# A change to a kernel

A Trainium2 kernel in Tile. Each change is traced through the code before it is run; then its result is given, and at the end why.

## The inputs

From the reference program:

~~~python
D_MODEL = 2048
BATCH = 1
SEQ = 512
DEPTH = 1
MEM_LEN = 256
HEAD_DIM = 128
N_CONV_GROUPS = 4
CONV_W = N_CONV_GROUPS * HEAD_DIM
CONV_K = 31
N_FOX_HEADS = 8
FOX_W = N_FOX_HEADS * HEAD_DIM
N_MEM_HEADS = 4
MEM_W = N_MEM_HEADS * HEAD_DIM
MIX_W = CONV_W + FOX_W + MEM_W
Q_BLOCK = 128
EPS = 1e-6
FORGET_BIAS_INIT = 2.0
SPLITS = (
    CONV_W,
    2 * CONV_W,
    3 * CONV_W,
    3 * CONV_W + FOX_W,
    3 * CONV_W + 2 * FOX_W,
    3 * CONV_W + 3 * FOX_W,
    3 * CONV_W + 3 * FOX_W + N_FOX_HEADS,
    3 * CONV_W + 4 * FOX_W + N_FOX_HEADS,
    3 * CONV_W + 4 * FOX_W + N_FOX_HEADS + MEM_W,
)
D_IN = 3 * CONV_W + 4 * FOX_W + N_FOX_HEADS + 2 * MEM_W
kernel_name = "hybrid_conformer_fox_memory_layer"
_drawn_inputs = setup_inputs
def setup_inputs(seed: int = 0) -> dict:
    key = jax.random.key(seed)
    ks = jax.random.split(key, 16)
    n = jax.random.normal
    f32 = jnp.float32
    return {
        "x": n(ks[0], (BATCH, SEQ, D_MODEL), f32),
        "mem": n(ks[1], (BATCH, MEM_LEN, D_MODEL), f32),
        "norm_g": 1.0 + 0.05 * n(ks[2], (DEPTH, D_MODEL), f32),
        "mem_norm_g": 1.0 + 0.05 * n(ks[3], (DEPTH, D_MODEL), f32),
        "w_in": n(ks[4], (DEPTH, D_MODEL, D_IN), f32) * D_MODEL ** -0.5,
        "b_f": FORGET_BIAS_INIT + 0.1 * n(ks[5], (DEPTH, N_FOX_HEADS), f32),
        "conv_w": n(ks[6], (DEPTH, CONV_K, CONV_W), f32) * CONV_K ** -0.5,
        "conv_b": 0.02 * n(ks[7], (DEPTH, CONV_W), f32),
        "conv_ln_g": 1.0 + 0.05 * n(ks[8], (DEPTH, CONV_W), f32),
        "conv_ln_b": 0.02 * n(ks[9], (DEPTH, CONV_W), f32),
        "w_conv_pw": n(ks[10], (DEPTH, CONV_W, CONV_W), f32) * CONV_W ** -0.5,
        "w_mem_kv": n(ks[11], (DEPTH, D_MODEL, 2 * MEM_W), f32) * D_MODEL ** -0.5,
        "w_out": n(ks[12], (DEPTH, MIX_W, D_MODEL), f32) * MIX_W ** -0.5,
        "final_g": 1.0 + 0.05 * n(ks[13], (D_MODEL,), f32),
    }
def setup_inputs(seed=0):
    import zlib
    import numpy as np
    out = dict(_drawn_inputs(seed))
    spreads = {}
    factors = {'norm_g': 2.746,
     'mem_norm_g': 8.0,
     'b_f': 52.72,
     'conv_b': 7.977,
     'conv_ln_g': 5.575,
     'conv_ln_b': 36.416}
    for name, (base, spread) in spreads.items():
        noise = np.random.default_rng([zlib.crc32(name.encode()), seed]).standard_normal(out[name].shape)
        drawn = base * np.exp(spread * noise) if base else spread * noise
        out[name] = __import__('jax').numpy.asarray(drawn.astype(out[name].dtype))
    for name, factor in factors.items():
        out[name] = (out[name] * factor).astype(out[name].dtype)
    return out
~~~

## The kernel

This version passes the check below.

~~~python
import math
from collections import deque
from contextlib import ExitStack
import concourse.bass as bass
import concourse.tile as tile
from concourse import mybir
from concourse._compat import with_exitstack
from concourse.masks import make_identity
F32 = mybir.dt.float32
F32R = mybir.dt.float32r
BF16 = mybir.dt.bfloat16
AF = mybir.ActivationFunctionType
ALU = mybir.AluOpType
AX = mybir.AxisListType
P = 128
S = 512
D = 2048
KT = D // P
NT = S // P
M = 256
MT = M // P
CW = 512
FW = 1024
MW = 512
NH = 8
NM = 4
TAPS = 31
EPS = 1e-6
SC = P ** -0.5
MASKED = -3.0e38
WARM = 16
PLAIN = 1
C_A, C_B, C_G = 0, CW, 2 * CW
F_Q = 3 * CW
F_K = F_Q + FW
F_V = F_K + FW
F_F = F_V + FW
F_G = F_F + NH
M_Q = F_G + FW
M_G = M_Q + MW
@with_exitstack
def hybrid_layer_kernel(
    ctx: ExitStack,
    tc: tile.TileContext,
    x: bass.AP,
    mem: bass.AP,
    norm_g: bass.AP,
    mem_norm_g: bass.AP,
    w_in: bass.AP,
    b_f: bass.AP,
    conv_w: bass.AP,
    conv_b: bass.AP,
    conv_ln_g: bass.AP,
    conv_ln_b: bass.AP,
    w_conv_pw: bass.AP,
    w_mem_kv: bass.AP,
    w_out: bass.AP,
    final_g: bass.AP,
    out: bass.AP,
):
    nc = tc.nc
    x, mem, out = x[0], mem[0], out[0]
    w_in, w_mem_kv, w_out, w_pw = w_in[0], w_mem_kv[0], w_out[0], w_conv_pw[0]
    const = ctx.enter_context(tc.tile_pool(name="const", bufs=1))
    wp = ctx.enter_context(tc.tile_pool(name="wp", bufs=2))
    dr = ctx.enter_context(tc.tile_pool(name="dr", bufs=1, space=bass.MemoryType.DRAM))
    yd = [dr.tile([P, S], F32, name=f"yd{k}") for k in range(KT)]
    ps_pj = ctx.enter_context(tc.tile_pool(name="ps_pj", bufs=5, space=bass.MemoryType.PSUM))
    ps_at = ctx.enter_context(tc.tile_pool(name="ps_at", bufs=3, space=bass.MemoryType.PSUM))
    uid = [0]
    def nm(s):
        uid[0] += 1
        return f"{s}_{uid[0]}"
    def pj(shape=(P, S)):
        return ps_pj.tile(list(shape), F32, tag="pj", name=nm("pj"))
    def at(shape=(P, S)):
        return ps_at.tile(list(shape), F32, tag="at", name=nm("at"))
    def split(hi, lo, src, scale=None):
        if scale is None:
            nc.scalar.copy(hi, src)
            nc.vector.tensor_tensor(lo, src, hi.bitcast(F32), ALU.subtract)
        else:
            nc.scalar.activation(hi, src, AF.Identity, scale=scale)
            nc.vector.scalar_tensor_tensor(
                lo, src, scale, hi.bitcast(F32), ALU.mult, ALU.subtract
            )
    def mm3(o, a, b, start, stop):
        (ah, al), (bh, bl) = a, b
        nc.tensor.matmul(o, ah, bh, start=start, stop=False)
        nc.tensor.matmul(o, ah, bl, start=False, stop=False)
        nc.tensor.matmul(o, al, bh, start=False, stop=stop)
    bg = deque()
    def background(n):
        for _ in range(min(n, len(bg))):
            bg.popleft()()
    def raw_tile(n, c):
        return wp.tile([P, n, c], F32, tag="raw", name=nm("raw"), bufs=6)
    def operand(src, out=None):
        if out is None:
            out = tuple(
                wp.tile(list(src.shape), F32R, tag=t, name=nm(t), bufs=3) for t in ("whi", "wlo")
            )
        split(*out, src)
        return out
    def weights(src, n, c, raw=None, hold=None):
        half = n // 2
        src = src.rearrange("(k p) f -> p k f", p=P)
        parts = []
        for j in range(2):
            rows = slice(j * half, (j + 1) * half)
            r = raw_tile(half, c) if raw is None else raw[:, rows, :]
            nc.sync.dma_start(out=r, in_=src[:, rows, :])
            parts.append(operand(r, tuple(t[:, rows, :] for t in hold) if hold else None))
        return lambda k: tuple(t[:, k % half, :] for t in parts[k // half])
    ident = const.tile([P, P], F32, name="ident")
    make_identity(nc, ident)
    mean_r = const.tile([P, P], F32R, name="mean_r")
    half_neg = const.tile([P, 1], F32, name="half_neg")
    nc.vector.memset(half_neg, -0.5)
    NROW = 2 * KT + 3 * (CW // P)
    cols = const.tile([P, NROW], F32, name="cols")
    cwt = const.tile([P, CW // P, TAPS], F32, name="cwt")
    bf_t = const.tile([NH, 1], F32, name="bf_t")
    ccol = const.tile([P, NT, NH], F32, name="ccol")
    LO = 32
    c_parts = const.tile([LO + NH, S], F32R, name="c_parts")
    nc.vector.memset(c_parts.bitcast(F32), 0.0)
    sel = const.tile([LO + NH, NH], F32R, name="sel")
    nc.vector.memset(sel.bitcast(F32), 0.0)
    for r in (0, LO):
        nc.vector.tensor_copy(sel[r : r + NH, :], ident[r : r + NH, r : r + NH])
    hpool = ctx.enter_context(ExitStack())
    ht = hpool.enter_context(tc.tile_pool(name="ht", bufs=1, side="right"))
    hs_ = [tuple(ht.tile([P, 2, S], F32R, name=f"h{w}{g}") for w in "hl") for g in range(KT // 2)]
    h_hi = [hs_[k // 2][0][:, k % 2, :] for k in range(KT)]
    h_lo = [hs_[k // 2][1][:, k % 2, :] for k in range(KT)]
    mpool = ctx.enter_context(ExitStack())
    mkv = mpool.enter_context(tc.tile_pool(name="mkv", bufs=1, side="right"))
    mk = [mkv.tile([P, NM, M], F32R, name=f"mk{i}") for i in range(2)]
    mv = [mkv.tile([P, MT, MW], F32R, name=f"mv{i}") for i in range(2)]
    with tc.tile_pool(name="start", bufs=1) as st:
        m_hi = [st.tile([P, M], F32R, name=f"mh{k}") for k in range(KT)]
        m_lo = [st.tile([P, M], F32R, name=f"ml{k}") for k in range(KT)]
        mean_f = st.tile([P, P], F32, name="mean_f")
        nc.vector.memset(mean_f, 1.0 / CW)
        nc.vector.tensor_copy(mean_r, mean_f)
        mgain = st.tile([KT, P], F32, name="mgain")
        nc.sync.dma_start(out=mgain, in_=mem_norm_g[0].rearrange("(k p) -> k p", p=P))
        pt = at((P, P))
        for _ in range(WARM):
            nc.tensor.transpose(pt, ident, ident)
        def load_small():
            small = st.tile([NROW - KT, P], F32, name="small")
            r = 0
            for src in (norm_g[0], conv_b[0], conv_ln_g[0], conv_ln_b[0]):
                k = src.shape[0] // P
                nc.gpsimd.dma_start(out=small[r : r + k, :], in_=src.rearrange("(k p) -> k p", p=P))
                r += k
            cwr = st.tile([TAPS, CW], F32, name="cwr")
            nc.gpsimd.dma_start(out=cwr, in_=conv_w[0])
            nc.gpsimd.dma_start(out=bf_t, in_=b_f.rearrange("o h -> h o"))
            return small, cwr
        mrow = [st.tile([P, D], F32, tag="rows", name=f"mr{t}", bufs=4) for t in range(MT)]
        xrows = []
        def load_x(t):
            xrows.append(st.tile([P, D], F32, tag="rows", name=f"xr{t}", bufs=4))
            nc.sync.dma_start(out=xrows[t], in_=x[t * P : (t + 1) * P, :])
        def sum_squares(rs, xt):
            junk = st.tile([P, D], BF16, tag="junk", name=nm("junk"), bufs=1)
            nc.scalar.activation(junk, xt, AF.Square, accum_out=rs)
        def rstd(rs):
            nc.vector.tensor_scalar(rs, rs, 1.0 / D, EPS, ALU.mult, ALU.add)
            nc.gpsimd.tensor_tensor(
                rs, rs, half_neg[:, 0:1].to_broadcast(list(rs.shape)), ALU.pow
            )
        def norm_x(t):
            rs = st.tile([P, 1], F32, tag="rs", name=nm("rs"), bufs=4)
            sum_squares(rs, xrows[t])
            rstd(rs)
            nc.vector.tensor_scalar(xrows[t], xrows[t], rs, None, ALU.mult)
        QC = D // 4
        os_ = [pj() for _ in range(MT)]
        wvs = []
        for q in range(4):
            qs = slice(q * QC, (q + 1) * QC)
            for t in range(MT):
                nc.sync.dma_start(out=mrow[t][:, qs], in_=mem[t * P : (t + 1) * P, qs])
            raw = None
            if q >= 2:
                raw = st.tile([P, D], F32, tag="rows", name=f"rv{q}", bufs=4)
                raw = raw.rearrange("p (k f) -> p k f", f=MW)
            wvs.append(weights(w_mem_kv[q * QC : (q + 1) * QC, MW : 2 * MW], 4, MW, raw))
            if q == 0:
                small, cwr = load_small()
                pt = at((P, KT))
                nc.tensor.transpose(pt, mgain, ident[:KT, :KT])
                nc.vector.tensor_copy(cols[:, :KT], pt)
            for k in range(4 * q, 4 * q + 4):
                pt = at((P, M))
                for t in range(MT):
                    nc.tensor.transpose(
                        pt[:, t * P : (t + 1) * P], mrow[t][:, k * P : (k + 1) * P], ident
                    )
                split(m_hi[k], m_lo[k], pt, scale=cols[:, k : k + 1])
            for kk in range(4):
                k = 4 * q + kk
                for t in range(MT):
                    sl = slice(t * P, (t + 1) * P)
                    mm3(os_[t], (m_hi[k][:, sl], m_lo[k][:, sl]), wvs[q](kk), k == 0, k == KT - 1)
        rsm = st.tile([P, MT], F32, name="rsm")
        for t in range(MT):
            sum_squares(rsm[:, t : t + 1], mrow[t])
        rstd(rsm)
        diag = st.tile([P, MT, P], F32, name="diag")
        for t in range(MT):
            nc.vector.tensor_scalar(diag[:, t, :], ident, rsm[:, t : t + 1], None, ALU.mult)
            split(mv[0][:, t, :], mv[1][:, t, :], os_[t], scale=rsm[:, t : t + 1])
        ones = st.tile([P, P], F32, name="ones")
        nc.vector.memset(ones, 1.0)
        rbc = st.tile([P, M], F32, name="rbc")
        pt = at((P, NROW - KT))
        nc.tensor.transpose(pt, small, ident[: NROW - KT, : NROW - KT])
        nc.vector.tensor_copy(cols[:, KT:], pt)
        def x_column(k):
            pt = (at, pj)[k % 2]()
            for t in range(NT):
                nc.tensor.transpose(
                    pt[:, t * P : (t + 1) * P], xrows[t][:, k * P : (k + 1) * P], ident
                )
            split(h_hi[k], h_lo[k], pt, scale=cols[:, KT + k : KT + k + 1])
        for h in range(NM):
            wk = weights(w_mem_kv[:, h * P : (h + 1) * P], KT, P)
            load_x(h)
            norm_x(h)
            o = pj((P, M))
            for k in range(KT):
                mm3(o, wk(k), (m_hi[k], m_lo[k]), k == 0, k == KT - 1)
                if h == NM - 1:
                    x_column(k)
            if h == 0:
                pt = at((P, M))
                for t in range(MT):
                    nc.tensor.matmul(
                        pt[:, t * P : (t + 1) * P], ones, diag[:, t, :], start=True, stop=True
                    )
                nc.vector.tensor_copy(rbc, pt)
            kt = st.tile([P, M], F32, tag="kt", name=nm("kt"), bufs=1)
            nc.vector.tensor_tensor(kt, o, rbc, ALU.mult)
            split(mk[0][:, h, :], mk[1][:, h, :], kt)
        pt = at((P, (CW // P) * TAPS))
        for c in range(CW // P):
            nc.tensor.transpose(
                pt[:, c * TAPS : (c + 1) * TAPS], cwr[:, c * P : (c + 1) * P], ident[:TAPS, :TAPS]
            )
        nc.vector.tensor_copy(cwt.rearrange("p c j -> p (c j)"), pt)
    conv_b_c = lambda c: cols[:, 2 * KT + c : 2 * KT + c + 1]
    ln_g_c = lambda c: cols[:, 2 * KT + 4 + c : 2 * KT + 5 + c]
    ln_b_c = lambda c: cols[:, 2 * KT + 8 + c : 2 * KT + 9 + c]
    def project(f0, per=0):
        w = weights(w_in[:, f0 : f0 + P], KT, P)
        o = pj()
        for k in range(KT):
            mm3(o, w(k), (h_hi[k], h_lo[k]), k == 0, k == KT - 1)
        background(per)
        return o
    def silu_of(pool, o, tag, bufs):
        sg = pool.tile([P, S], F32, tag=tag, name=nm(tag), bufs=bufs)
        nc.scalar.activation(sg, o, AF.Sigmoid)
        nc.vector.tensor_tensor(sg, o, sg, ALU.mult)
        return sg
    NC = CW // P
    PAD = TAPS - 1
    with tc.tile_pool(name="conv", bufs=1, reuse_waits="tile") as cp:
        cs = [tuple(cp.tile([P, S], F32R, name=f"cs{w}{c}") for w in "hl") for c in range(NC)]
        acc = [cp.tile([P, S], F32, tag=f"acc{c}", name=f"acc{c}") for c in range(NC)]
        def taps_of(c, up):
            a = acc[c]
            def first():
                nc.vector.tensor_scalar(
                    a, up[:, 0:S], cwt[:, c, 0:1], conv_b_c(c), ALU.mult, ALU.add
                )
            def tap(j):
                return lambda: nc.vector.scalar_tensor_tensor(
                    a, up[:, j : j + S], cwt[:, c, j : j + 1], a, ALU.mult, ALU.add
                )
            bg.append(first)
            bg.extend(tap(j) for j in range(1, TAPS))
        def conv_in(c):
            oa = project(C_A + c * P, 6)
            ob = project(C_B + c * P, 6)
            up = cp.tile([P, PAD + S], F32, tag="up", name=nm("up"), bufs=3)
            nc.gpsimd.memset(up[:, 0:PAD], 0.0)
            sg = cp.tile([P, S], F32, tag="sgb", name=nm("sgb"), bufs=2)
            nc.scalar.activation(sg, ob, AF.Sigmoid)
            nc.vector.tensor_tensor(up[:, PAD:], oa, sg, ALU.mult)
            taps_of(c, up)
        def mem_query(ma, h):
            o = project(M_Q + h * P, 7)
            qh = ma.tile([P, S], F32R, tag="qh", name=nm("qh"), bufs=1)
            ql = ma.tile([P, S], F32R, tag="ql", name=nm("ql"), bufs=1)
            split(qh, ql, o)
            return qh, ql
        def mem_probs(ma, h, q):
            qh, ql = q
            pr = []
            for i2 in range(2):
                sp = at((P, 2, M))
                for j in range(2):
                    sl = slice((2 * i2 + j) * P, (2 * i2 + j + 1) * P)
                    mm3(sp[:, j, :], (qh[:, sl], ql[:, sl]), (mk[0][:, h, :], mk[1][:, h, :]), True, True)
                ng = ma.tile([P, 2], F32, tag="ng", name=nm("ng"), bufs=4)
                nc.vector.tensor_reduce(ng, sp, AX.X, ALU.max, negate=True)
                nc.vector.tensor_scalar(ng, ng, SC, None, ALU.mult)
                pp = ma.tile([P, 2, M], F32, tag="pp", name=nm("pp"), bufs=2)
                sm = ma.tile([P, 2], F32, tag="sm", name=nm("sm"), bufs=4)
                for j in range(2):
                    nc.scalar.activation(
                        pp[:, j, :], sp[:, j, :], AF.Exp,
                        bias=ng[:, j : j + 1], scale=SC, accum_out=sm[:, j : j + 1],
                    )
                nc.vector.reciprocal(sm, sm)
                for j in range(2):
                    nc.vector.tensor_scalar(pp[:, j, :], pp[:, j, :], sm[:, j : j + 1], None, ALU.mult)
                pr.append(pp)
            return pr
        def mem_attend(ma, h, pr, gate):
            pts = []
            for mt in range(MT):
                tp = at()
                for i in range(NT):
                    nc.tensor.transpose(
                        tp[:, i * P : (i + 1) * P], pr[i // 2][:, i % 2, mt * P : (mt + 1) * P], ident
                    )
                th = ma.tile([P, S], F32R, tag="th", name=nm("th"), bufs=2)
                tl = ma.tile([P, S], F32R, tag="tl", name=nm("tl"), bufs=2)
                split(th, tl, tp)
                pts.append((th, tl))
            ov = at()
            for mt in range(MT):
                hs = slice(h * P, (h + 1) * P)
                mm3(ov, (mv[0][:, mt, hs], mv[1][:, mt, hs]), pts[mt], mt == 0, mt == MT - 1)
            nc.vector.tensor_tensor(gate, ov, gate, ALU.mult)
            nc.gpsimd.dma_start(out=yd[12 + h], in_=gate)
        fgs = {}
        def forget_logits(fg):
            wf = fg.tile([P, KT, NH], F32, name="wf")
            nc.gpsimd.dma_start(
                out=wf, in_=w_in[:, F_F : F_F + NH].rearrange("(k p) f -> p k f", p=P)
            )
            wfs = fg.tile([P, KT, P], F32R, name="wfs")
            nc.gpsimd.memset(wfs.bitcast(F32), 0.0)
            split(wfs[:, :, 0:NH], wfs[:, :, NH : 2 * NH], wf)
            fo = pj()
            for k in range(KT):
                nc.tensor.matmul(fo, wfs[:, k, :], h_hi[k], start=k == 0, stop=False)
                nc.tensor.matmul(fo, wfs[:, k, :], h_lo[k], start=False, stop=k == KT - 1)
            f2 = fg.tile([2 * NH, S], F32, name="f2")
            nc.vector.tensor_copy(f2, fo[: 2 * NH, :])
            fl = fg.tile([NH, S], F32, name="fl")
            nc.gpsimd.dma_start(out=fl, in_=f2[NH : 2 * NH, :])
            fgs.update(f2=f2, fl=fl)
        def log_sigmoid(fg):
            z, e = fgs["f2"][:NH, :], fgs["fl"]
            nc.vector.tensor_tensor(z, z, e, ALU.add)
            nc.vector.tensor_scalar(z, z, bf_t, None, ALU.add)
            nc.vector.scalar_tensor_tensor(e, z, -1.0, z, ALU.mult, ALU.max)
            nc.scalar.activation(e, e, AF.Exp, scale=-1.0)
            u = fg.tile([NH, S], F32, name="u")
            nc.vector.tensor_scalar(u, e, 1.0, None, ALU.add)
            lu = fg.tile([NH, S], F32, name="lu")
            nc.scalar.activation(lu, u, AF.Ln)
            nc.vector.scalar_tensor_tensor(e, u, -1.0, e, ALU.add, ALU.subtract)
            nc.vector.reciprocal(u, u)
            nc.vector.tensor_tensor(e, e, u, ALU.mult)
            nc.vector.tensor_tensor(lu, lu, e, ALU.subtract)
            HALF = S // 2
            cs = [fg.tile([NH, HALF + S], F32, name=f"cs{i}") for i in range(2)]
            for t in cs:
                nc.vector.memset(t[:, :HALF], 0.0)
            nc.vector.scalar_tensor_tensor(cs[0][:, HALF:], z, 0.0, lu, ALU.min, ALU.subtract)
            cur, step = 0, 1
            def double(a, b, step):
                return lambda: nc.vector.tensor_tensor(
                    b[:, HALF:], a[:, HALF:], a[:, HALF - step : HALF - step + S], ALU.add
                )
            adds = []
            while step < S:
                adds.append(double(cs[cur], cs[1 - cur], step))
                cur, step = 1 - cur, 2 * step
            c = cs[cur][:, HALF:]
            adds.append(lambda: split(c_parts[:NH], c_parts[LO:], c))
            fgs["c"] = c
            for f in reversed(adds):
                bg.appendleft(f)
        def forget_columns():
            c = fgs["c"]
            pc = at((P, NT * NH))
            for i in range(NT):
                nc.tensor.transpose(
                    pc[:, i * NH : (i + 1) * NH], c[:, i * P : (i + 1) * P], ident[:NH, :NH]
                )
            nc.vector.tensor_copy(ccol.rearrange("p i h -> p (i h)"), pc)
        conv_in(0)
        with tc.tile_pool(name="fg", bufs=1, reuse_waits="tile") as fg:
            forget_logits(fg)
            conv_in(1)
            log_sigmoid(fg)
            conv_in(2)
            forget_columns()
        conv_in(3)
        with tc.tile_pool(name="matt", bufs=1, reuse_waits="tile") as ma:
            gates = []
            def conv_gate(c):
                tag, bufs = ("sgb", 2) if c < 2 else (f"acc{c}", 1)
                gates.append(silu_of(cp, project(C_G + c * P), tag, bufs))
            def spare():
                return cp.tile([P, PAD + S], F32, tag="up", name=nm("up"), bufs=3)[:, :S]
            def over_channels(total):
                hi, lo = cs[0]
                split(hi, lo, total)
                m = pj()
                nc.tensor.matmul(m, mean_r, hi, start=True, stop=False)
                nc.tensor.matmul(m, mean_r, lo, start=False, stop=True)
                return m
            def centre():
                total = spare()
                nc.vector.tensor_tensor(total, acc[0], acc[1], ALU.add)
                for c in range(2, NC):
                    nc.vector.tensor_tensor(total, total, acc[c], ALU.add)
                mu = over_channels(total)
                for c in range(NC):
                    nc.vector.tensor_tensor(acc[c], acc[c], mu, ALU.subtract)
            def normalise():
                total, sq = spare(), spare()
                nc.vector.tensor_tensor(total, acc[0], acc[0], ALU.mult)
                for c in range(1, NC):
                    nc.vector.tensor_tensor(sq, acc[c], acc[c], ALU.mult)
                    nc.vector.tensor_tensor(total, total, sq, ALU.add)
                var = over_channels(total)
                ve, rs = spare(), spare()
                nc.vector.tensor_scalar(ve, var, EPS, None, ALU.add)
                nc.scalar.activation(rs, ve, AF.Ln)
                nc.scalar.activation(rs, rs, AF.Exp, scale=-0.5)
                nc.vector.tensor_tensor(ve, ve, rs, ALU.mult)
                nc.vector.scalar_tensor_tensor(ve, ve, -0.5, rs, ALU.mult, ALU.mult)
                nc.vector.scalar_tensor_tensor(rs, ve, 1.5, rs, ALU.add, ALU.mult)
                for c in range(NC):
                    nc.vector.tensor_tensor(acc[c], acc[c], rs, ALU.mult)
                for c in range(NC):
                    a = acc[c]
                    sg = spare()
                    nc.scalar.activation(sg, a, AF.Sigmoid, bias=ln_b_c(c), scale=ln_g_c(c))
                    nc.vector.tensor_scalar(a, a, ln_g_c(c), ln_b_c(c), ALU.mult, ALU.add)
                    nc.vector.tensor_tensor(a, a, sg, ALU.mult)
                    split(*cs[c], a)
            pending = None
            for h in range(NM):
                q = mem_query(ma, h)
                if pending:
                    mem_attend(ma, *pending)
                if h == NM - 1:
                    background(len(bg))
                    centre()
                gate = silu_of(ma, project(M_G + h * P, 8), "mgate", 2)
                if h == NM - 1:
                    normalise()
                pending = (h, mem_probs(ma, h, q), gate)
            conv_gate(0)
            mem_attend(ma, *pending)
        mpool.close()
        spool = hpool.enter_context(
            tc.tile_pool(name="sums", bufs=1, side="right", reuse_waits="tile")
        )
        sums = [
            [tuple(spool.tile([P, 2, M], F32R, name=f"s{i}{w}{g}") for w in "hl") for g in range(4)]
            for i in range(3)
        ]
        def quarter(g, feature, token):
            sl = slice(token * M, (token + 1) * M)
            return tuple(t[:, :, sl] for t in hs_[g + 4 * feature])
        tpool = ctx.enter_context(ExitStack())
        stmp = tpool.enter_context(tc.tile_pool(name="stmp", bufs=1, reuse_waits="tile"))
        def tmp(tag):
            return stmp.tile([P, 2, M], F32, tag=tag, name=nm(tag), bufs=1)
        def whole(out, parts):
            hi, lo = parts
            nc.vector.tensor_tensor(out, hi.bitcast(F32), lo.bitcast(F32), ALU.add)
        def first_sums(g):
            t1, t2, t3 = tmp("t1"), tmp("t2"), tmp("t3")
            whole(t1, quarter(g, 0, 1))
            whole(t2, quarter(g, 1, 1))
            nc.vector.tensor_tensor(t2, t1, t2, ALU.add)
            split(*sums[0][g], t2)
            whole(t3, quarter(g, 0, 0))
            nc.vector.tensor_tensor(t1, t3, t1, ALU.subtract)
            split(*sums[2][g], t1)
            nc.vector.tensor_tensor(t2, t2, t3, ALU.subtract)
            split(*sums[1][g], t2)
        def last_sum(g, t1, t2):
            whole(t1, quarter(g, 1, 0))
            whole(t2, sums[1][g])
            nc.vector.tensor_tensor(t1, t1, t2, ALU.subtract)
            split(*quarter(g, 0, 1), t1)
        for c in range(1, NC):
            conv_gate(c)
            if c < 3:
                first_sums(2 * c - 2)
                first_sums(2 * c - 1)
        os_ = [pj() for _ in range(NC)]
        wpw = weights(w_pw, NC, CW)
        for k in range(NC):
            wh, wl = wpw(k)
            for c in range(NC):
                cs_ = slice(c * P, (c + 1) * P)
                mm3(os_[c], (wh[:, cs_], wl[:, cs_]), cs[k], k == 0, k == NC - 1)
        for c in range(NC):
            nc.vector.tensor_tensor(gates[c], os_[c], gates[c], ALU.mult)
            nc.gpsimd.dma_start(out=yd[c], in_=gates[c])
        tpool.close()
    with tc.tile_pool(name="fox", bufs=1, reuse_waits="tile") as fx:
        pth = [fx.tile([P, max(S - j * P, M)], F32R, name=f"pth{j}") for j in range(NT)]
        ptl = [fx.tile([P, max(S - j * P, M)], F32R, name=f"ptl{j}") for j in range(NT)]
        nc.vector.memset(pth[NT - 1][:, 0:P].bitcast(F32), 0.0)
        nc.vector.memset(ptl[NT - 1][:, 0:P].bitcast(F32), 0.0)
        a11 = [quarter(g, 0, 0) for g in range(4)]
        a12 = [quarter(g, 1, 0) for g in range(4)]
        a22 = [quarter(g, 1, 1) for g in range(4)]
        s4 = [quarter(g, 0, 1) for g in range(4)]
        s1, s2, s3 = sums
        def plus(o, p, q):
            with tc.high_priority():
                nc.vector.tensor_tensor(o, p, q, ALU.add)
        def less(o, p, q):
            nc.vector.tensor_tensor(o, p, q, ALU.subtract)
        def kept(src, tag):
            t = fx.tile([P, M], F32, tag=tag, name=nm(tag), bufs=2)
            with tc.high_priority():
                nc.scalar.copy(t, src)
            return t
        def pair(fa, fb):
            HK = KT // 2
            def load(f0, half):
                r = raw_tile(HK, P)
                rows = slice(half * HK * P, (half + 1) * HK * P)
                nc.sync.dma_start(
                    out=r, in_=w_in[rows, f0 : f0 + P].rearrange("(k p) f -> p k f", p=P)
                )
                return r
            def product(o, w, a, start=False):
                wh, wl = operand(w)
                for k in range(HK):
                    ah, al = (t[:, k % 2, :] for t in a[k // 2])
                    for i, (p, q) in enumerate(((wh, ah), (wh, al), (wl, ah))):
                        nc.tensor.matmul(
                            o, p[:, k, :], q, start=start and k == 0 and i == 0,
                            stop=k == HK - 1 and i == 2, skip_group_check=True,
                        )
            b11, b12, b22, b21 = load(fa, 0), load(fb, 0), load(fb, 1), load(fa, 1)
            x1, zo, x2 = (pj((P, M)) for _ in range(3))
            product(x1, b11, a11, start=True)
            yield
            p1 = kept(x1, "p1")
            less(b11, b12, b11)
            product(zo, b11, s1, start=True)
            p5 = kept(zo, "p5")
            less(b11, b22, b11)
            product(x2, b11, s2, start=True)
            plus(x2, x2, p1)
            u2 = kept(x2, "u2")
            product(x1, b21, a12)
            product(zo, b22, s4)
            less(b12, b22, b12)
            product(x2, b12, s3)
            col = fx.tile([P, S], F32, tag="col", name=nm("col"), bufs=2)
            plus(col[:, M:], x2, p5)
            plus(col[:, :M], zo, u2)
            less(b21, b21, b11)
            yield
            product(x2, b21, a22)
            yield (x1, x2), col
        def parts(tag):
            return tuple(fx.tile([P, S], F32R, tag=tag + w, name=nm(tag)) for w in "hl")
        def halves(t):
            return [t[:, :M], t[:, M:]]
        def queries_keys(xs, col):
            q, k = parts("fq"), parts("fk")
            split(*k, col)
            for x_, hi, lo in zip(xs, halves(q[0]), halves(q[1])):
                split(hi, lo, x_)
            return q, k
        def gate_values(xs, col):
            gate = fx.tile([P, S], F32, tag="fgate", name=nm("fgate"), bufs=2)
            for x_, g in zip(xs, halves(gate)):
                nc.scalar.activation(g, x_, AF.Sigmoid)
                nc.vector.tensor_tensor(g, x_, g, ALU.mult)
            vp = at()
            for j in range(NT):
                sl = slice(j * P, (j + 1) * P)
                nc.tensor.transpose(vp[:, sl], col[:, sl], ident)
            v = tuple(fx.tile([P, NT, P], F32R, tag=t, name=nm(t)) for t in ("vh", "vl"))
            split(*v, vp.rearrange("p (j d) -> p j d", d=P))
            return gate, v
        def probs(h, q, k):
            cb = at()
            nc.tensor.matmul(cb, sel[:, h : h + 1].to_broadcast([LO + NH, P]), c_parts, start=True, stop=True)
            res = []
            for i in range(NT):
                n = (i + 1) * P
                sl = slice(i * P, n)
                b = fx.tile([P, n], F32, tag=f"b{i}", name=nm("b"))
                nc.scalar.activation(b, cb[:, :n], AF.Identity, scale=-1.0, bias=ccol[:, i, h : h + 1])
                nc.gpsimd.affine_select(
                    out=b[:, sl], in_=b[:, sl], pattern=[[-1, P]], compare_op=ALU.is_ge,
                    fill=MASKED, base=0, channel_multiplier=1,
                )
                w = max(n, M)
                sp = at((P, w))
                mm3(sp, (q[0][:, sl], q[1][:, sl]), (k[0][:, :w], k[1][:, :w]), True, True)
                nc.vector.scalar_tensor_tensor(b, sp[:, :n], SC, b, ALU.mult, ALU.add)
                ng = fx.tile([P, 1], F32, tag="ng", name=nm("ng"), bufs=4)
                nc.vector.tensor_reduce(ng, b, AX.X, ALU.max, negate=True)
                sm = fx.tile([P, 1], F32, tag="sm", name=nm("sm"), bufs=4)
                nc.scalar.activation(b, b, AF.Exp, bias=ng, accum_out=sm)
                nc.vector.reciprocal(sm, sm)
                nc.vector.tensor_scalar(b, b, sm, None, ALU.mult)
                res.append(b)
            return res
        def attend(h, v, pr, gate):
            vh, vl = v
            ov = at()
            for j in range(NT):
                n = S - j * P
                tp = at((P, n))
                for i in range(j, NT):
                    nc.tensor.transpose(
                        tp[:, (i - j) * P : (i - j + 1) * P], pr[i][:, j * P : (j + 1) * P], ident
                    )
                w = max(n, M)
                split(pth[j][:, w - n :], ptl[j][:, w - n :], tp)
            for j in range(NT):
                w = max(S - j * P, M)
                mm3(
                    ov[:, S - w :], (vh[:, j, :], vl[:, j, :]), (pth[j], ptl[j]),
                    j == 0, j == NT - 1,
                )
            nc.vector.tensor_tensor(gate, ov, gate, ALU.mult)
            nc.gpsimd.dma_start(out=yd[4 + h], in_=gate)
        pr = {}
        def after_qk(h):
            return lambda xs, col: pr.update({h: probs(h, *queries_keys(xs, col))})
        def after_gv(h):
            def f(xs, col):
                gate, v = gate_values(xs, col)
                attend(h, v, pr.pop(h), gate)
            return f
        def plain_pair(fa, fb):
            oa, ob = project(fa), project(fb)
            yield
            col = fx.tile([P, S], F32, tag="col", name=nm("col"), bufs=2)
            nc.scalar.copy(col, ob)
            yield
            yield halves(oa), col
        work = []
        for h in range(NH):
            work.append((F_Q + h * P, F_K + h * P, after_qk(h)))
            work.append((F_G + h * P, F_V + h * P, after_gv(h)))
        before = None
        for i, (fa, fb, then) in enumerate(work + [(None, None, None)]):
            if fa is not None:
                steps = (plain_pair if i < PLAIN else pair)(fa, fb)
                next(steps)
            if i == PLAIN - 1:
                for g in range(4):
                    t1, t2 = (
                        fx.tile([P, 2, M], F32, tag="col", name=nm("t"), bufs=2) for _ in range(2)
                    )
                    last_sum(g, t1, t2)
            if before:
                before[1](*next(before[0]))
            if fa is not None:
                next(steps)
                before = (steps, then)
    hpool.close()
    with tc.tile_pool(name="outp", bufs=1, side="right", reuse_waits="tile") as op:
        order = [0, 1, 2, 3, 12, 13, 14, 15, 4, 5, 6, 7, 8, 9, 10, 11]
        ys = {}
        def parts_of(ks):
            for k in ks:
                ys[k] = tuple(op.tile([P, S], F32R, name=f"y{w}{k}") for w in "hl")
        parts_of(order[:8])
        res = [op.tile([P, D], F32, name=f"res{t}") for t in range(NT)]
        first = True
        for k in order:
            yf = op.tile([P, S], F32, tag="yf", name=nm("yf"), bufs=8)
            if k == order[8]:
                parts_of(order[8:])
            nc.sync.dma_start(out=yf, in_=yd[k])
            split(*ys[k], yf)
        gb = op.tile([P, D], F32, name="gb")
        def residual():
            for t in range(NT):
                nc.sync.dma_start(out=res[t], in_=x[t * P : (t + 1) * P, :])
            nc.sync.dma_start(out=gb, in_=final_g[None, :].to_broadcast([P, D]))
        sst = [op.tile([P, 5], F32, name=f"sst{t}") for t in range(NT)]
        NB = D // S
        for n in range(NB):
            cs_ = slice(n * S, (n + 1) * S)
            final = n == NB - 1
            os_ = [pj() for _ in range(NT)] if n % 2 == 0 else [pj()] + [at() for _ in range(NT - 1)]
            def chunk(q, hold=None):
                k0 = order[4 * q]
                return weights(w_out[k0 * P : (k0 + 4) * P, cs_], 4, S, hold=hold)
            def product(t, q, kk, w):
                yh, yl = ys[order[4 * q] + kk]
                sl = slice(t * P, (t + 1) * P)
                mm3(os_[t], (yh[:, sl], yl[:, sl]), w(kk), q == 0 and kk == 0, q == 3 and kk == 3)
            for q in range(2 if final else 4):
                w = chunk(q)
                for kk in range(4):
                    for t in range(NT):
                        product(t, q, kk, w)
                if n == 0 and q == 1:
                    residual()
            if final:
                held = [op.tile([P, 4, S], F32R, name=nm("held")) for _ in range(2)]
                ws = [chunk(2), chunk(3, held)]
            for t in range(NT):
                if final:
                    for q in (2, 3):
                        for kk in range(4):
                            product(t, q, kk, ws[q - 2])
                rt = res[t][:, cs_]
                nc.vector.tensor_tensor(rt, rt, os_[t], ALU.add)
                junk = op.tile([P, S], F32, tag="junk2", name=nm("junk2"), bufs=2)
                nc.scalar.activation(junk, rt, AF.Square, accum_out=sst[t][:, n : n + 1])
                if not final:
                    nc.vector.tensor_tensor(rt, rt, gb[:, cs_], ALU.mult)
                    if n == NB - 2:
                        nc.vector.tensor_reduce(sst[t][:, NB : NB + 1], sst[t][:, : NB - 1], AX.X, ALU.add)
                        nc.vector.tensor_scalar(
                            sst[t][:, NB : NB + 1], sst[t][:, NB : NB + 1], EPS * D, None, ALU.add
                        )
                    continue
                rs = op.tile([P, 1], F32, tag="frs", name=nm("frs"), bufs=4)
                nc.vector.tensor_scalar(
                    rs, sst[t][:, n : n + 1], sst[t][:, NB : NB + 1], 1.0 / D, ALU.add, ALU.mult
                )
                nc.gpsimd.tensor_tensor(rs, rs, half_neg, ALU.pow)
                nc.vector.tensor_tensor(rt, rt, gb[:, cs_], ALU.mult)
                for part in range(NB):
                    ps = slice(part * S, (part + 1) * S)
                    if part % 2 == 0:
                        nc.vector.tensor_scalar(res[t][:, ps], res[t][:, ps], rs, None, ALU.mult)
                    else:
                        nc.scalar.activation(res[t][:, ps], res[t][:, ps], AF.Copy, scale=rs)
                    nc.sync.dma_start(out=out[t * P : (t + 1) * P, ps], in_=res[t][:, ps])
_INS = [
    'x', 'mem', 'norm_g', 'mem_norm_g', 'w_in', 'b_f', 'conv_w', 'conv_b', 'conv_ln_g',
    'conv_ln_b', 'w_conv_pw', 'w_mem_kv', 'w_out', 'final_g',
]
_OUTS = [((1, S, D), 'float32')]
def kernel(**inputs):
    import numpy as _np
    import concourse.bacc as _bacc
    import concourse.tile as _tile
    from concourse import mybir as _mybir
    from concourse.bass_utils import run_bass_kernel_spmd as _run
    nc = _bacc.Bacc("TRN2", target_bir_lowering=False, num_devices=1)
    arrays, args = {}, []
    for name in _INS:
        a = _np.ascontiguousarray(inputs[name])
        arrays[f"in_{name}_dram"] = a
        args.append(nc.dram_tensor(f"in_{name}_dram", a.shape, _mybir.dt.from_np(a.dtype), kind="ExternalInput").ap())
    for i, (shape, dtype) in enumerate(_OUTS):
        dt = _mybir.dt.from_np(_np.dtype(dtype))
        args.append(nc.dram_tensor(f"out_{i}_dram", shape, dt, kind="ExternalOutput").ap())
    with _tile.TileContext(nc, schedule_with_timeline_sim=True) as tc:
        hybrid_layer_kernel(tc, *args)
    r = _run(nc, [arrays], core_ids=[0])
    return r.results[0]["out_0_dram"]
~~~

## The check

Each version is built for the chip and then run in the instruction-level simulator with its race detector on. The run must end, and the outputs must be finite and agree with the reference within bounds. A version can fail by a data race, a semaphore race, a deadlock, NaN or inf, wrong values, a read of memory that it has not written, or a refusal by the build. The simulator fills memory that was never written with NaN and refuses most reads of bytes that still belong to an earlier tile. Tile gives a tile its slot at its first write; tiles of one tag take their slots in the order in which the code first writes them, while other ready work may be reordered; a deadlock over slots is found when the kernel is built.

## Change 1, to the kernel above

~~~diff
--- before.py
+++ after.py
@@ -129,9 +129,11 @@
     nc.vector.memset(sel.bitcast(F32), 0.0)
     for r in (0, LO):
         nc.vector.tensor_copy(sel[r : r + NH, :], ident[r : r + NH, r : r + NH])
-    hpool = ctx.enter_context(ExitStack())
-    ht = hpool.enter_context(tc.tile_pool(name="ht", bufs=1, side="right"))
-    hs_ = [tuple(ht.tile([P, 2, S], F32R, name=f"h{w}{g}") for w in "hl") for g in range(KT // 2)]
+    ht = ctx.enter_context(tc.tile_pool(name="ht", bufs=1, side="right", reuse_waits="tile"))
+    hs_ = [
+        tuple(ht.tile([P, 2, S], F32R, tag=f"h{w}{g}", name=f"h{w}{g}") for w in "hl")
+        for g in range(KT // 2)
+    ]
     h_hi = [hs_[k // 2][0][:, k % 2, :] for k in range(KT)]
     h_lo = [hs_[k // 2][1][:, k % 2, :] for k in range(KT)]
     mpool = ctx.enter_context(ExitStack())
@@ -468,11 +470,11 @@
             conv_gate(0)
             mem_attend(ma, *pending)
         mpool.close()
-        spool = hpool.enter_context(
+        spool = ctx.enter_context(
             tc.tile_pool(name="sums", bufs=1, side="right", reuse_waits="tile")
         )
         sums = [
-            [tuple(spool.tile([P, 2, M], F32R, name=f"s{i}{w}{g}") for w in "hl") for g in range(4)]
+            [tuple(spool.tile([P, 2, M], F32R, tag=f"s{i}{w}{g}", name=f"s{i}{w}{g}") for w in "hl") for g in range(4)]
             for i in range(3)
         ]
         def quarter(g, feature, token):
@@ -517,6 +519,43 @@
             nc.vector.tensor_tensor(gates[c], os_[c], gates[c], ALU.mult)
             nc.gpsimd.dma_start(out=yd[c], in_=gates[c])
         tpool.close()
+    order = [0, 1, 2, 3, 12, 13, 14, 15, 4, 5, 6, 7, 8, 9, 10, 11]
+    NB = D // S
+    ys = {}
+    ahead = deque()
+    chunks = deque((n, q) for n in range(NB) for q in range(4))
+    def queued(dst, src):
+        tc.keep_in_program_order(nc.sync.dma_start(out=dst, in_=src))
+    def room_h(w, g):
+        return ht.tile([P, 2, S], F32R, tag=f"h{w}{g}", name=nm("rh"))
+    def room_s(i, w, g, dt=F32R):
+        return spool.tile([P, S], dt, tag=f"s{i}{w}{g}", name=nm("rs"))
+    def y_parts(k):
+        i = order.index(k)
+        if i < 8:
+            ys[k] = tuple(room_s(1 + i // 4, w, i % 4) for w in "hl")
+        else:
+            t = room_h("hl"[i % 2], (i - 8) // 2)
+            ys[k] = (t[:, 0, :], t[:, 1, :])
+        return ys[k]
+    def load_ys(ks):
+        for i, k in enumerate(ks):
+            yf = room_s(0, "hl"[i % 2], i % 8 // 2, F32)
+            queued(yf, yd[k])
+            split(*y_parts(k), yf)
+    def load_chunk():
+        if not chunks:
+            return
+        n, q = chunks.popleft()
+        for j in range(2):
+            r = raw_tile(2, S)
+            k0 = order[4 * q] + 2 * j
+            src = w_out[k0 * P : (k0 + 2) * P, n * S : (n + 1) * S]
+            queued(r, src.rearrange("(k p) f -> p k f", p=P))
+            ahead.append(r)
+    def chunk(hold=(None, None)):
+        parts = [operand(ahead.popleft(), hold[j]) for j in range(2)]
+        return lambda k: tuple(t[:, k % 2, :] for t in parts[k // 2])
     with tc.tile_pool(name="fox", bufs=1, reuse_waits="tile") as fx:
         pth = [fx.tile([P, max(S - j * P, M)], F32R, name=f"pth{j}") for j in range(NT)]
         ptl = [fx.tile([P, max(S - j * P, M)], F32R, name=f"ptl{j}") for j in range(NT)]
@@ -644,7 +683,10 @@
                     j == 0, j == NT - 1,
                 )
             nc.vector.tensor_tensor(gate, ov, gate, ALU.mult)
-            nc.gpsimd.dma_start(out=yd[4 + h], in_=gate)
+            if h < NH - 1:
+                nc.gpsimd.dma_start(out=yd[4 + h], in_=gate)
+            else:
+                split(*y_parts(4 + h), gate)
         pr = {}
         def after_qk(h):
             return lambda xs, col: pr.update({h: probs(h, *queries_keys(xs, col))})
@@ -675,85 +717,89 @@
                         fx.tile([P, 2, M], F32, tag="col", name=nm("t"), bufs=2) for _ in range(2)
                     )
                     last_sum(g, t1, t2)
+            if fa is None:
+                load_chunk()
+                load_ys(order[:8])
+                load_chunk()
+                load_chunk()
+                load_ys(order[8:15])
             if before:
                 before[1](*next(before[0]))
             if fa is not None:
                 next(steps)
                 before = (steps, then)
-    hpool.close()
-    with tc.tile_pool(name="outp", bufs=1, side="right", reuse_waits="tile") as op:
-        order = [0, 1, 2, 3, 12, 13, 14, 15, 4, 5, 6, 7, 8, 9, 10, 11]
-        ys = {}
-        def parts_of(ks):
-            for k in ks:
-                ys[k] = tuple(op.tile([P, S], F32R, name=f"y{w}{k}") for w in "hl")
-        parts_of(order[:8])
-        res = [op.tile([P, D], F32, name=f"res{t}") for t in range(NT)]
-        first = True
-        for k in order:
-            yf = op.tile([P, S], F32, tag="yf", name=nm("yf"), bufs=8)
-            if k == order[8]:
-                parts_of(order[8:])
-            nc.sync.dma_start(out=yf, in_=yd[k])
-            split(*ys[k], yf)
-        gb = op.tile([P, D], F32, name="gb")
-        def residual():
-            for t in range(NT):
-                nc.sync.dma_start(out=res[t], in_=x[t * P : (t + 1) * P, :])
-            nc.sync.dma_start(out=gb, in_=final_g[None, :].to_broadcast([P, D]))
+    with tc.tile_pool(name="outp", bufs=1, reuse_waits="tile") as op:
         sst = [op.tile([P, 5], F32, name=f"sst{t}") for t in range(NT)]
-        NB = D // S
+        rss = [op.tile([P, 1], F32, name=f"rs{t}") for t in range(NT)]
+        junks = [op.tile([P, S], F32, name=f"junk{i}") for i in range(2)]
+        res = [op.tile([P, NB, S], F32, name=f"res{t}") for t in range(NT - 1)]
+        wide = [
+            [ht.tile([P, 2, S], F32, tag=f"h{w}{g}", name=nm("wide")) for w in "hl"] for g in (4, 5)
+        ]
+        def res_(t, n):
+            return res[t][:, n, :] if t < NT - 1 else wide[0][n // 2][:, n % 2, :]
+        def gain(n):
+            return wide[1][n // 2][:, n % 2, :]
+        def load_residual(t):
+            if t < NT - 1:
+                queued(res[t].rearrange("p n f -> p (n f)"), x[t * P : (t + 1) * P, :])
+                return
+            for j in range(2):
+                sl = slice(2 * j * S, 2 * (j + 1) * S)
+                if t < NT:
+                    src = x[t * P : (t + 1) * P, sl]
+                else:
+                    src = final_g[None, sl].to_broadcast([P, 2 * S])
+                queued(wide[t - NT + 1][j].rearrange("p n f -> p (n f)"), src)
         for n in range(NB):
-            cs_ = slice(n * S, (n + 1) * S)
             final = n == NB - 1
             os_ = [pj() for _ in range(NT)] if n % 2 == 0 else [pj()] + [at() for _ in range(NT - 1)]
-            def chunk(q, hold=None):
-                k0 = order[4 * q]
-                return weights(w_out[k0 * P : (k0 + 4) * P, cs_], 4, S, hold=hold)
             def product(t, q, kk, w):
                 yh, yl = ys[order[4 * q] + kk]
                 sl = slice(t * P, (t + 1) * P)
                 mm3(os_[t], (yh[:, sl], yl[:, sl]), w(kk), q == 0 and kk == 0, q == 3 and kk == 3)
             for q in range(2 if final else 4):
-                w = chunk(q)
+                w = chunk()
+                load_chunk()
+                if n == 0:
+                    for t in ((0,), (1,), (2, 3), (NT,))[q]:
+                        load_residual(t)
                 for kk in range(4):
                     for t in range(NT):
                         product(t, q, kk, w)
-                if n == 0 and q == 1:
-                    residual()
             if final:
-                held = [op.tile([P, 4, S], F32R, name=nm("held")) for _ in range(2)]
-                ws = [chunk(2), chunk(3, held)]
+                ws = [chunk(), chunk([(room_h("h", g), room_h("l", g)) for g in (6, 7)])]
             for t in range(NT):
                 if final:
                     for q in (2, 3):
                         for kk in range(4):
                             product(t, q, kk, ws[q - 2])
-                rt = res[t][:, cs_]
+                rt = res_(t, n)
                 nc.vector.tensor_tensor(rt, rt, os_[t], ALU.add)
-                junk = op.tile([P, S], F32, tag="junk2", name=nm("junk2"), bufs=2)
+                junk = junks[t % 2]
                 nc.scalar.activation(junk, rt, AF.Square, accum_out=sst[t][:, n : n + 1])
                 if not final:
-                    nc.vector.tensor_tensor(rt, rt, gb[:, cs_], ALU.mult)
+                    nc.vector.tensor_tensor(rt, rt, gain(n), ALU.mult)
                     if n == NB - 2:
                         nc.vector.tensor_reduce(sst[t][:, NB : NB + 1], sst[t][:, : NB - 1], AX.X, ALU.add)
                         nc.vector.tensor_scalar(
                             sst[t][:, NB : NB + 1], sst[t][:, NB : NB + 1], EPS * D, None, ALU.add
                         )
                     continue
-                rs = op.tile([P, 1], F32, tag="frs", name=nm("frs"), bufs=4)
+                rs = rss[t]
                 nc.vector.tensor_scalar(
                     rs, sst[t][:, n : n + 1], sst[t][:, NB : NB + 1], 1.0 / D, ALU.add, ALU.mult
                 )
                 nc.gpsimd.tensor_tensor(rs, rs, half_neg, ALU.pow)
-                nc.vector.tensor_tensor(rt, rt, gb[:, cs_], ALU.mult)
+                nc.vector.tensor_tensor(rt, rt, gain(n), ALU.mult)
                 for part in range(NB):
                     ps = slice(part * S, (part + 1) * S)
+                    rp = res_(t, part)
                     if part % 2 == 0:
-                        nc.vector.tensor_scalar(res[t][:, ps], res[t][:, ps], rs, None, ALU.mult)
+                        nc.vector.tensor_scalar(rp, rp, rs, None, ALU.mult)
                     else:
-                        nc.scalar.activation(res[t][:, ps], res[t][:, ps], AF.Copy, scale=rs)
-                    nc.sync.dma_start(out=out[t * P : (t + 1) * P, ps], in_=res[t][:, ps])
+                        nc.scalar.activation(rp, rp, AF.Copy, scale=rs)
+                    nc.sync.dma_start(out=out[t * P : (t + 1) * P, ps], in_=rp)
 _INS = [
     'x', 'mem', 'norm_g', 'mem_norm_g', 'w_in', 'b_f', 'conv_w', 'conv_b', 'conv_ln_g',
     'conv_ln_b', 'w_conv_pw', 'w_mem_kv', 'w_out', 'final_g',
~~~

### Trace

1. Hunks in order.
 - `ht` moves from `hpool` to `ctx`, gains `reuse_waits="tile"`, and its 16 tiles get tags `h{w}{g}`.
 - `spool` moves to `ctx`, and its 24 tiles get tags `s{i}{w}{g}`.
 - New helpers: `queued`, `room_h`, `room_s`, `y_parts`, `load_ys`, `load_chunk`, `chunk`, touching the h, s and `raw` tags, `yd` and `w_out`.
 - The store of head 7 becomes a split into `y_parts(11)`.
 - At the None trip of the work loop, 3 chunk loads and 15 y loads come before the last `before[1]`.
 - `outp` moves to the left side with `res` for 3 row blocks, `junks` and `rss`. `wide` takes tags h4, l4, h5, l5; held weights take h6, l6, h7, l7. Output indexing goes through `res_` and `gain`.

2. Sizes under shared tags. `ht` tiles are [P,2,512] of 4 bytes, 4096 B; `room_h` and `wide` are equal to that. Sums tiles are [P,2,256], 2048 B; `room_s` [P,512] is 2048 B. `raw_tile(2, S)` is 4096 B, like `raw_tile(8, 128)`. No tag grows.

3. Who still reads the sums when `room_s` rewrites them? s1 is read by `product(zo, b11, s1...)` before the first yield, s2 likewise later, s3 by `product(x2, b12, s3)` before the second yield. Work item 15 runs both phases in trip 15. The y loads come in trip 16. `last_sum` reads `sums[1]` only at trip 0. All old readers precede the new writers in program order, so release of the old tile supplies the wait.

4. Who still reads `hs_` when the second eight y tiles arrive? `y_parts` for i=8..15 gives h0,l0,h1,l1,h2,l2,h3,l3. `hs_[0..3]` hold a11 (first phase) and s4 (`product(zo, b22, s4)`, second phase). The only late reader is `product(x2, b21, a22)`, in trip 16 after the loads. a22 is `quarter(g, 1, 1)`, which is `hs_[g + 4]`, hence groups 4 to 7. Groups 0 to 3 are untouched by it. `wide` and the held weights use 4 to 7 only after trip 16 in the code. The overlap question is answered by the index.

5. y mapping. First eight: `room_s(1 + i // 4, w, i % 4)` covers s1* and s2* once each, 16 tiles. Staging `yf` uses s0 tags, `"hl"[i%2], i%8//2`: 8 distinct for the first call, 7 reused in the second, each behind the split that read it. Head 7 is k=11, i=15, tag l3; `order[8:15]` stops at k=10, so nobody reads the unwritten `yd[11]`. `yd[10]` is stored by `attend(6)`, work 13, processed in trip 14. `yd[12..15]` and `yd[0..3]` are stored in the conv section. Every `yd` read has an earlier writer.

6. Can the raw slots lock? Tag `raw` has 6 slots. In trip 16 three `load_chunk` calls ask for 6, while b21 of pair 15 still holds one: its last read, `operand(w)` in the third phase, is later in the code. The sixth raw DMA therefore has no slot at its turn, and the kept order on the sync queue puts the second batch of `yf` loads behind it. What does b21's operand need? The values from `less(b21, b21, b11)`, issued earlier; whi and wlo slots, freed by phase 2 matmuls; ACT and VectorE. None depends on a queued DMA. The y splits placed earlier in code would block those engines only if they were issued first, yet they are not ready without their `yf`, and ready work may be reordered ahead. The first `load_ys` batch sits before raws 3 to 6 in sync order and completes by itself. So no cycle, provided `keep_in_program_order` binds just the sync DMAs; its body is not printed and the Trainium skill does not describe it.

7. Does the rest of trip 16 wait on those loads? `gate_values` takes `fgate`, `at` and `vh` slots; `attend` uses `pth`; its last split writes l3, whose old tile was last read in phase 2. The loads are not needed. The three pj tiles of the pair free after `gate_values`, so the four pj of n=0 fit the 5 buffers eventually.

8. Chunk counts. Loaded: 3 up front, then one per q trip: 4+4+4+2 = 14 calls, 13 effective, total 16. Consumed: 14 in the loop plus 2 at the end, 16. Each in-loop `chunk()` frees 2 raws before `load_chunk()` wants 2, so at most 6 are live. On the first trip chunk (0,0) pops raws 1 and 2; on a middle trip (1,2) the deque leads by three; on the last, chunk (3,3) goes to the held tiles. `k0 = order[4 * q] + 2 * j` gives bases 0, 12, 4, 8, matching `ys[order[4 * q] + kk]`.

9. Operand slots at the end: `chunk()` for (3,2) takes 2 of 3 whi while (3,1) may hold 2; the second waits for matmuls already issued. (3,3) uses h6, l6, h7, l7 as `(hi, lo)` pairs of [P,2,512] F32R. Their split writes match the raw shape.

10. Residual and gain. n=0: q=0 loads t=0, q=1 t=1, q=2 t=2 and 3, q=3 t=4. For t=3, `wide[0][j]` gets columns 1024j to 1024j+1023; `res_(3, n)` reads `[n//2][:, n%2, :]`, the same columns. t=4 fills `wide[1]` from `final_g`, read by `gain(n)`. All are loaded before the first `tensor_tensor(rt, rt, os_[t])` in code. For n=3, `rp` covers parts 0..3, equal to the former slices. `res[0]` in the left pool waits for fox tiles; those end with `attend(7)`, which awaits no later sync DMA.

11. Operand legality. F32R matmul operands are still produced by `split`; DMAs go to F32 tiles with F32 sources, so no cast falls on sync. `gate` is SBUF. `junks`, `rss` are plain tracked tiles with the same readers and writers as before.

12. Space in the last part, per partition: ht 64 KiB, sums 48, wp 24+24, outp 24+4 plus small, const about 4: about 192 KiB against about 208. In the fox part nothing was added. Pool nesting: `spool` sits above `ht` on the right once `mpool` is closed, and `ctx` unwinds them in reverse.

13. Weighing: no unordered access, unwritten read or wrong index was found. The riskiest access is the sixth raw DMA against b21's slot; `product(x2, b21, a22)` needs nothing behind it, which closes it if other work may pass. A slot deadlock is the residual risk; the forecast is a pass.

Verdict before the run: it passes the check (chance of passing: 80 in 100).

### Result

The version passed the check.

## Why change 1 passed

A near version read memory that it had not written, or went out of bounds:

~~~text
RuntimeError: Attempt to read data for sbuf tensor wide_1046_7454 (id: 967) accessed memory that's potentially conflicting with
  - hh5_116 (line 134, id: 25)
~~~

From that version to this one:

~~~diff
--- before.py
+++ after.py
@@ -718,6 +718,5 @@
                     )
                     last_sum(g, t1, t2)
-            else_ = fa is None
-            if else_:
+            if fa is None:
                 load_chunk()
                 load_ys(order[:8])
@@ -753,5 +752,4 @@
                     src = final_g[None, sl].to_broadcast([P, 2 * S])
                 queued(wide[t - NT + 1][j].rearrange("p n f -> p (n f)"), src)
-        later = deque(range(NT + 1))
         for n in range(NB):
             final = n == NB - 1
@@ -764,6 +762,7 @@
                 w = chunk()
                 load_chunk()
-                if later:
-                    load_residual(later.popleft())
+                if n == 0:
+                    for t in ((0,), (1,), (2, 3), (NT,))[q]:
+                        load_residual(t)
                 for kk in range(4):
                     for t in range(NT):
~~~

The place that could most easily break is a `wide` tile read before its load. `wide[1]` holds the gain row, and `gain(n)` is first read in the evacuation of n = 0, by `nc.vector.tensor_tensor(rt, rt, gain(n), ALU.mult)`.

In this version `for t in ((0,), (1,), (2, 3), (NT,))[q]` runs while n is 0. It makes all five `load_residual` calls in the four q trips, the last with t = 4. That call fills both halves of `wide[1]` from `final_g` before the first evacuation.

The near version popped one item per trip from `deque(range(NT + 1))`. Five items over four trips left t = 4 for n = 1, q = 0, after `gain(0)` had been read. Its message names a `wide` tile against `hh5_116`. The tile `wide[1][0]` takes tag `hh5`, whose earlier tile is the h part of group 5, so the read met bytes that still belonged to it. The instruction is not named, but only `gain(0)` and `gain(1)` read `wide[1][0]`, and `gain(1)` comes after the load of t = 4, so the reader is `gain(0)`.

Two rules decide: Tile gives a tile its slot at its first write, and the simulator refuses most reads of an earlier tile's bytes. They come from the check's text, and the message shows the second. What the near version does on a chip is not run.

The trace in hindsight. The forecast was right. Step 10 decided it: it lists t = 4 at q = 3 and places every load before the first `tensor_tensor(rt, rt, os_[t])`.

Step 3 is false where it says "before the first yield". `product(zo, b11, s1, start=True)` stands after the first `yield`, in the second phase. Trip 15 still runs both phases, so its conclusion holds.

Step 6 rested on the unprinted body of `keep_in_program_order` and on ready work passing the waiting splits. The pass settles that the sixth raw slot causes no deadlock in the build or simulator. The space sum of step 12 recounts to 192 KiB, and the build accepted it.

To carry over. When loads into reused tiles are spread over loop trips, count the loads against the trips before the first read of each tile, above all when there is one more load than trips.
